# A change to a kernel

A Trainium2 kernel in Tile for eight cores. Each change is traced through the code before it is run; then its result is given, and at the end why.

## The inputs

From the reference program:

~~~python
D_MODEL = 1024
BATCH = 1
SEQ = 512
DEPTH = 2
GRID_W = 64
Q_BLOCK = 128
HEAD_DIM = 64
EPS = 1e-6
A_HEADS = 8
A_KV_HEADS = 2
A_GROUP = A_HEADS // A_KV_HEADS
A_WIDTH = A_HEADS * HEAD_DIM
A_KV_WIDTH = A_KV_HEADS * HEAD_DIM
ROPE_THETA = 10000.0
B_WIDTH = D_MODEL // 2
B_GROUPS = 8
CONV_WIDTH = 31
EVEN_IN = A_WIDTH + 2 * A_KV_WIDTH + 2 * B_WIDTH
EVEN_MIX = A_WIDTH + B_WIDTH
C_HEADS = 8
C_HEAD_DIM = D_MODEL // (2 * C_HEADS)
C_WIDTH = 2 * C_HEADS * C_HEAD_DIM
ODD_IN = 3 * C_WIDTH
REL_BUCKETS = 32
REL_MAX_DIST = 128
MOE_GROUPS = 4
MOE_PER_GROUP = 8
MOE_EXPERTS = MOE_GROUPS * MOE_PER_GROUP
MOE_TOPK = 2
MOE_HIDDEN = 512
MOE_BLOCK = 128
N_EVEN = (DEPTH + 1) // 2
N_ODD = DEPTH // 2
kernel_name = 'hybrid_gqa_conformer_diffattn_hmoe_encoder'
~~~

The reference program's inputs, by name, type and shape, before any split over the cores:

~~~text
x: bfloat16 [1, 512, 1024]
norm_mix: bfloat16 [2, 1024]
norm_ffn: bfloat16 [2, 1024]
norm_final: bfloat16 [1024]
ev_w_in: bfloat16 [1, 1024, 1792]
ev_q_norm: bfloat16 [1, 64]
ev_k_norm: bfloat16 [1, 64]
ev_conv_w: bfloat16 [1, 31, 512]
ev_conv_b: bfloat16 [1, 512]
ev_gn_g: bfloat16 [1, 512]
ev_gn_b: bfloat16 [1, 512]
ev_w_out: bfloat16 [1, 1024, 1024]
od_w_in: bfloat16 [1, 1024, 3072]
od_lam_q1: bfloat16 [1, 64]
od_lam_k1: bfloat16 [1, 64]
od_lam_q2: bfloat16 [1, 64]
od_lam_k2: bfloat16 [1, 64]
od_subln: bfloat16 [1, 128]
od_w_out: bfloat16 [1, 1024, 1024]
rel_bias: bfloat16 [32, 8]
moe_w_group: bfloat16 [2, 1024, 4]
moe_b_group: bfloat16 [2, 4]
moe_w_expert: bfloat16 [2, 1024, 32]
moe_b_expert: bfloat16 [2, 32]
moe_w1: bfloat16 [2, 32, 1024, 512]
moe_w3: bfloat16 [2, 32, 1024, 512]
moe_w2: bfloat16 [2, 32, 512, 1024]
~~~

## The kernel

This version passes the check below. Parts that the changes do not touch are left out, as marked.

~~~python
import math
import numpy as np
import concourse.bass as bass
from concourse import mybir
F32 = mybir.dt.float32
BF = mybir.dt.bfloat16
I32 = mybir.dt.int32
ALU = mybir.AluOpType
ACT = mybir.ActivationFunctionType
AX = mybir.AxisListType
ET = mybir.EngineType
GROUPS = [list(range(8))]
LAM_INIT = 0.8 - 0.6 * math.exp(-0.3)
def input_shard_spec():
    a8 = ("core_a", "core_b", "hbm")
    return {
        "rel_bias": (None, a8),
        "ev_conv_w": (None, None, a8),
        "ev_conv_b": (None, a8),
        "ev_gn_g": (None, a8),
        "ev_gn_b": (None, a8),
    }
def _bucket(rel):
    nb, max_exact = 16, 8
    ret = np.where(rel > 0, nb, 0)
    n = np.abs(rel)
    nf = np.maximum(n, 1).astype(np.float32)
    large = max_exact + (
        np.log(nf / np.float32(max_exact)) / np.float32(math.log(128 / max_exact)) * np.float32(nb - max_exact)
    ).astype(np.int32)
    large = np.minimum(large, nb - 1)
    return ret + np.where(n < max_exact, n, large)
def _constants():
# ... lines 34 to 44 left out
    cf[:, 256:288] = np.tile(64.0 * np.arange(4) + 1, 8)[None, :]
    cf[:, 288:352] = (p[:, None] % 64 == np.arange(64)[None, :]) - 1.0 / 64
    cf[:, 352:368] = np.tile(64 + 128.0 * np.arange(4), 4)[None, :]
# ... lines 48 to 65 left out
def kernel(tc, ins, outs):
    import ml_dtypes
    nc = tc.nc
    ins = {k: v[tuple(slice(None) for _ in v.shape)] for k, v in ins.items()}
    pin = [False]
    class Ordered:
        def __init__(self, eng):
            self.eng = eng
        def __getattr__(self, name):
            f = getattr(self.eng, name)
            if not pin[0] or not callable(f):
                return f
            def call(*a, **k):
                r = f(*a, **k)
                if isinstance(r, bass.BassInstruction):
                    tc.keep_in_program_order(r)
                return r
            return call
    V, S, T, P, D = (Ordered(e) for e in (nc.vector, nc.scalar, nc.tensor, nc.gpsimd, nc.sync))
# ... lines 85 to 90 left out
    bvec_d = nc.dram_tensor("bvec_scratch", [1, 1024], BF)
# ... lines 92 to 94 left out
    with contextlib.ExitStack() as es:
        cpool = es.enter_context(tc.tile_pool(name="consts", bufs=1))
        wpool = es.enter_context(tc.tile_pool(name="weights", bufs=1))
        sp = es.enter_context(tc.tile_pool(name="work", bufs=1))
        sm = es.enter_context(tc.tile_pool(name="small", bufs=1))
        s2p = es.enter_context(tc.tile_pool(name="mid", bufs=2))
        psp = es.enter_context(tc.psum_pool(name="ps", bufs=8))
        def ps(dt=F32):
            return psp.tile([128, 512 if dt == F32 else 1024], dt, tag="ps", name="ps")
        pin[0] = True
        rowa = cpool.tile([8, 128], BF, name="rowa")
        P.dma_start(out=rowa[:], in_=ins["norm_mix"][0:1].rearrange("l (k p) -> (l k) p", p=128))
        rowq = sp.tile([1, 128], BF, name="rowq")
        P.dma_start(out=rowq[:, 0:64], in_=ins["ev_q_norm"])
        P.dma_start(out=rowq[:, 64:128], in_=ins["ev_k_norm"])
        cB = cpool.tile([128, 896], BF, name="cB")
        D.dma_start(out=cB[:], in_=cb_d[:, :])
        win = ins["ev_w_in"][0].rearrange("(k p) n -> p k n", p=128)
        wz = wpool.tile([128, 8, 384], BF, tag="wz", name="wz")
        kvh = pid_sp // 4
        x = ins["x"]
        xf = sp.tile([128, 4, 1024], BF, tag="bigA", name="xf")
# ... lines 117 to 122 left out
        rope = sp.tile([128, 2, 4, 64], F32, tag="f1", name="rope")
        D.dma_start(out=rope[:].rearrange("p a c d -> p (a c d)"), in_=rope_d[:, :])
        cF = cpool.tile([128, 536], F32, name="cF")
# ... lines 126 to 128 left out
        rows = cpool.tile([36, 128], BF, name="rows")
        V.memset(rows[:], 0.0)
        cw2 = cpool.tile([16, 128], BF, name="cw2")
        V.memset(cw2[:], 0.0)
        rowp = sp.tile([1, 72], BF, name="rowp")
        rown = sp.tile([1, 1024], BF, tag="hT", name="rown")
        lamv = cpool.tile([1, 4, 64], BF, name="lamv")
        rbc = cpool.tile([32, 1], BF, name="rbc")
        ohs = sp.tile([32, 1024], BF, tag="oneT", name="ohs")
        wrb = sp.tile([128, 2, 8, 36], BF, tag="xb", name="wrb")
# ... lines 139 to 147 left out
        def after(inst, *deps):
            for d in deps:
                tc.add_manual_dep(inst.ins, d.ins.name,
                                  mybir.DependencyInfo(mybir.DependencyClass.Sync, mybir.DependencyReason.DATA),
                                  reason="dma window")
        chain = []
        def load(which, gate=()):
            for f in which:
                inst = f()
                after(inst, *gate)
                if len(chain) >= 2:
                    after(inst, chain[-2])
                chain.append(inst)
        def moe_tiles():
            return (wpool.tile([128, 4, 8, 512], BF, tag="w1", name="w1"),
                    wpool.tile([128, 4, 8, 512], BF, tag="w3", name="w3"),
                    wpool.tile([128, 4, 4, 1024], BF, tag="w2", name="w2"))
        def moe_loads(l, tiles):
            res = []
            for t, n in zip(tiles, ("moe_w1", "moe_w3", "moe_w2")):
                res.append([
                    (lambda t=t, n=n, g=g: D.dma_start(
                        out=t[:, g],
                        in_=ins[n][l, bass.ds(pid_sp + g * 8, 1)].rearrange("o (k p) n -> p (o k) n", p=128)))
                    for g in range(4)])
            return res
        wout = wpool.tile([128, 8, 1024], BF, tag="wout", name="wout")
# ... lines 175 to 179 left out
        xown = sp.tile([128, 512], BF, name="xown")
# ... lines 181 to 200 left out
        flip = [0]
        def evac(out, in_, scale=None):
            flip[0] ^= 1
            if flip[0]:
                if scale is None:
                    V.tensor_copy(out, in_)
                else:
                    V.tensor_scalar(out, in_, scale, None, ALU.mult)
            else:
                if scale is None:
                    S.copy(out, in_)
                else:
                    S.activation(out, in_, ACT.Copy, scale=scale)
        def rsq(ap):
            n = ap.free_size()
            mh = cF[:, 528:528 + n]
            if len(ap.shape) == 3:
                mh = mh.rearrange("p (a b) -> p a b", a=ap.shape[1])
            P.tensor_tensor(ap, ap, mh, ALU.pow)
        def rstd_of(xt):
            junk = sm.tile([128, 512], BF, name="junk")
            ss = sm.tile([128, 1], F32, name="ss")
            S.activation(junk[:], xt, ACT.Square, accum_out=ss[:])
            pq = ps()
            T.matmul(pq[:, 0:1], lhsT=cF[:, 128:256], rhs=ss[:], start=True, stop=True)
            r = sm.tile([128, 1], F32, name="rstd")
            V.tensor_scalar(r[:], pq[:, 0:1], 1e-6, None, ALU.add)
            rsq(r[:])
            return r
        def normalise(pn, pes, smes, ch):
            rse = s2p.tile([128, 1], F32, name="rse")
            V.reciprocal(rse[:], smes[ch][:])
            V.tensor_scalar(pn[:, ch, :], pes[ch][:], rse[:], None, ALU.mult)
        def exchange(dst, src, **kw):
            with tc.collective(replica_groups=GROUPS, shared_outs=[dst], sems=1) as cc:
                (r,) = cc.sems
                n = cc.remote_dma_broadcast_einops(dst, src, remote_sem=r, **kw)
                cc.wait_inc(r, 16, acquire=[dst])
        def warm(n):
            pw = ps()
            was, pin[0] = pin[0], True
            for _ in range(n):
                T.matmul(pw[:], lhsT=identB, rhs=cB[:, 0:512], start=True, stop=True)
            pin[0] = was
        def residual(pd, xres):
            T.matmul(pd[:], lhsT=identF if xres.dtype == F32 else identB, rhs=xres, start=True, stop=False)
        def out_proj(mix, wt, po, name, hook):
            for r in range(8):
                for dh in range(2):
                    mm = T.matmul(po[dh * 64:(dh + 1) * 64, :], lhsT=mix[:, r, :],
                                  rhs=wt[:, r, dh * 512:(dh + 1) * 512], start=False, stop=(r == 7))
                    if r == 0 and dh == 0:
                        hook(mm)
            xo = sp.tile([128, 512], F32, tag=name, name=name)
            V.tensor_copy(xo[:], po[:])
            return xo
        first_y = [None]
        def moe(l, x1, px1, weights, name, hook, extra=None):
# ... lines 259 to 263 left out
            xT = sp.tile([128, 4, 2, 2, 64], F32, tag="f2", name="xT")
# ... lines 265 to 267 left out
            msg = sp.tile([128, 512], BF, tag="msg", name="msg")
# ... lines 269 to 274 left out
            lg = sm.tile([128, 36], F32, name="lg")
            V.scalar_tensor_tensor(lg[:], plg[:, 0:36], r[:], gbc[:, l * 36:l * 36 + 36], ALU.mult, ALU.add)
            gm = sm.tile([128, 1], F32, name="gm")
            V.reduce_max(gm[:], lg[:, 0:4], axis=AX.X)
            oh = sm.tile([128, 4], F32, name="oh")
            V.tensor_scalar(oh[:], lg[:, 0:4], gm[:], 1.0, ALU.is_ge, ALU.subtract)
            em = sm.tile([128, 32], F32, name="em")
            V.scalar_tensor_tensor(em[:].rearrange("p (g i) -> p g i", g=4),
                                   oh[:].unsqueeze(2).to_broadcast([128, 4, 8]), 1e30,
                                   lg[:, 4:36].rearrange("p (g i) -> p g i", g=4), ALU.mult, ALU.add)
            m8 = sm.tile([128, 8], F32, name="m8")
            V.max(m8[:], em[:])
            nm = sm.tile([128, 2], F32, name="nm")
            V.tensor_scalar(nm[:, 0:1], m8[:, 0:1], -1.0, None, ALU.mult)
            V.tensor_scalar(nm[:, 1:2], gm[:], -1.0, None, ALU.mult)
            ee = sm.tile([128, 32], F32, name="ee")
            S.activation(ee[:], em[:], ACT.Exp, bias=nm[:, 0:1])
            ge = sm.tile([128, 4], F32, name="ge")
            gs = sm.tile([128, 1], F32, name="gs")
            S.activation(ge[:], lg[:, 0:4], ACT.Exp, bias=nm[:, 1:2], accum_out=gs[:])
            ex = sm.tile([128, 32], F32, name="ex")
            den = sm.tile([128, 1], F32, name="den")
            V.scalar_tensor_tensor(ex[:], em[:], m8[:, 1:2], ee[:], ALU.is_ge, ALU.mult, accum_out=den[:])
            dg = sm.tile([128, 1], F32, name="dg")
            V.tensor_tensor(dg[:], den[:], gs[:], ALU.mult)
            rd = sm.tile([128, 1], F32, name="rd")
            V.reciprocal(rd[:], dg[:])
            gmsg = sm.tile([128, 32], BF, name="gmsg")
            V.tensor_scalar(gmsg[:], ex[:], rd[:], None, ALU.mult)
            ev = sp.tile([128, 8, 512], BF, tag="bigB", name="ev")
            gev = sm.tile([128, 8, 32], BF, name="gev")
            with tc.collective(replica_groups=GROUPS, shared_outs=[ev[:], gev[:]], sems=2) as cc:
                ra, rb = cc.sems
                cc.remote_dma_broadcast_einops(ev[:], msg[:], remote_sem=ra, repeat="R p f -> S p R f")
                cc.remote_dma_broadcast_einops(gev[:], gmsg[:], remote_sem=rb, repeat="R p f -> S p R f")
                cc.wait_inc(rb, 16, acquire=[gev[:]])
                cc.wait_inc(ra, 16, acquire=[ev[:]])
            warm(12)
            if extra is not None:
                extra()
            gl = sm.tile([128, 8, 4], F32, name="gl")
# ... lines 316 to 318 left out
            M = sm.tile([128, 9, 4], BF, name="M")
            V.memset(M[:, 8, :], 0.0)
            V.tensor_scalar(M[:, 0:8, :], gl[:], 0.0, None, ALU.is_gt)
            gt = sm.tile([128, 8], BF, name="gt")
# ... lines 323 to 325 left out
            pv = pp[:, 0:36].rearrange("p (r e) -> p r e", e=4)
            T.matmul(pv, lhsT=cB[0:64, 512:640], rhs=M[0:64], start=True, stop=False)
            for R in range(8):
                T.matmul(pv[:, R + 1:9, :], lhsT=cB[0:64, 640:768],
                         rhs=M[0:64, R, :].unsqueeze(1).to_broadcast([64, 8 - R, 4]),
                         start=False, stop=(R == 7))
            rk = sm.tile([128, 9, 4], F32, name="rk")
            V.tensor_copy(rk[:], pv)
            t1 = sm.tile([128, 8, 4], F32, name="t1")
            V.scalar_tensor_tensor(t1[:], rk[:, 0:8, :], 64.0, M[:, 0:8, :], ALU.is_lt, ALU.mult)
            t2 = sm.tile([128, 8, 4], F32, name="t2")
            V.tensor_tensor(t2[:], rk[:, 0:8, :], cF[:, 256:288].rearrange("p (r e) -> p r e", e=4), ALU.add)
            t3 = sm.tile([128, 8, 4], F32, name="t3")
            V.tensor_tensor(t3[:], t1[:], t2[:], ALU.mult)
            slot = sm.tile([128, 8], F32, name="slot")
            V.reduce_sum(slot[:], t3[:], axis=AX.X)
            oneh = sp.tile([128, 8, 256], BF, tag="oneh", name="oneh")
            for R in range(8):
                V.tensor_scalar(oneh[:, R, :], cB[:, 256:512], slot[:, R:R + 1], None, ALU.is_equal)
            nr4 = sm.tile([128, 4, 4], F32, name="nr4")
            V.tensor_tensor(nr4[:], rk[:, 8, :].unsqueeze(2).to_broadcast([128, 4, 4]),
                            cF[:, 352:368].rearrange("p (e k) -> p e k", e=4), ALU.is_gt)
            nr = sm.tile([128, 4], F32, name="nr")
            V.reduce_sum(nr[:], nr4[:], axis=AX.X)
            cum = sm.tile([128, 5], F32, name="cum")
            V.memset(cum[:, 0:1], 0.0)
            for e in range(4):
                V.tensor_tensor(cum[:, e + 1:e + 2], cum[:, e:e + 1], nr[:, e:e + 1], ALU.add)
            bs = sm.tile([128, 4], F32, name="bs")
            V.tensor_scalar(bs[:], cum[:, 0:4], 128.0, -63.0, ALU.mult, ALU.add)
            o1 = sm.tile([128, 8, 4], F32, name="o1")
            V.scalar_tensor_tensor(o1[:], rk[:, 0:8, :], 64.0, M[:, 0:8, :], ALU.is_ge, ALU.mult)
            o2 = sm.tile([128, 8, 4], F32, name="o2")
            V.tensor_tensor(o2[:], rk[:, 0:8, :], bs[:].unsqueeze(1).to_broadcast([128, 8, 4]), ALU.add)
            V.tensor_tensor(o2[:], o2[:], o1[:], ALU.mult)
            ovs = sm.tile([128, 8], F32, name="ovs")
            V.reduce_sum(ovs[:], o2[:], axis=AX.X)
            ej = sm.tile([1, 8, 4], F32, name="ej")
            V.tensor_tensor(ej[:], cum[0:1, 1:5].unsqueeze(1).to_broadcast([1, 8, 4]),
                            cF[0:1, 368:400].rearrange("p (j e) -> p j e", e=4), ALU.is_le)
            ejs = sm.tile([1, 9], F32, name="ejs")
            V.reduce_sum(ejs[:, 0:8], ej[:], axis=AX.X)
            V.tensor_copy(ejs[:, 8:9], cum[0:1, 4:5])
            eji = sm.tile([1, 9], I32, name="eji")
            V.tensor_copy(eji[:], ejs[:])
            def gather(oh_t, n, xg):
                for c in range(4):
                    pgs = [ps(), ps()]
                    for R in range(8):
                        for dh in range(2):
                            h = slice(dh * 64, dh * 64 + 64)
                            T.matmul(pgs[dh][:, 0:n], lhsT=ev[h, R, c * 128:(c + 1) * 128], rhs=oh_t[h, R, :],
                                     start=(R == 0), stop=(R == 7))
                    for dh in range(2):
                        k = dh * 4 + c
                        evac(xg[:, k, :], pgs[dh][:, 0:n], scale=cols[:, 16 + l * 8 + k:17 + l * 8 + k])
            xg = sp.tile([128, 8, 256], BF, tag="xg", name="xg")
            gather(oneh, 256, xg)
            oneT = sp.tile([128, 2, 512], BF, tag="oneT", name="oneT")
            gsl = sm.tile([128, 2], F32, name="gsl")
            pgs_ = ps()
            for sc in range(2):
                po = ps(BF)
                for R in range(8):
                    T.transpose(po[:, R * 64:(R + 1) * 64], oneh[0:64, R, sc * 128:(sc + 1) * 128], identB[0:64, 0:64])
                evac(oneT[:, sc, :], po[:, 0:512])
                for R in range(8):
                    T.matmul(pgs_[:, sc:sc + 1], lhsT=oneh[0:64, R, sc * 128:(sc + 1) * 128], rhs=gt[0:64, R:R + 1],
                             start=(R == 0), stop=(R == 7))
            V.tensor_copy(gsl[:], pgs_[:, 0:2])
            def act_pair(hT, p1, p3, n):
                for o in range(0, n, 256):
                    q = slice(o, o + 256)
                    th = s2p.tile([128, 256], F32, tag="pe0", name="th")
                    S.activation(th[:], p1[:, q], ACT.Tanh, scale=0.5)
                    sg = s2p.tile([128, 256], F32, tag="pe1", name="sg")
                    V.scalar_tensor_tensor(sg[:], th[:], 1.0, p1[:, q], ALU.add, ALU.mult)
                    V.scalar_tensor_tensor(hT[:, q], sg[:], 0.5, p3[:, q], ALU.mult, ALU.mult)
            hT = sp.tile([128, 4, 4, 64], BF, tag="hT", name="hT")
            for e in range(4):
                ph = ps()
                for j, w in enumerate((w1, w3)):
                    for m in range(4):
                        for k in range(8):
                            T.matmul(ph[:, (j * 4 + m) * 64:(j * 4 + m + 1) * 64],
                                     lhsT=w[:, e, k, m * 128:(m + 1) * 128], rhs=xg[:, k, e * 64:(e + 1) * 64],
                                     start=(k == 0), stop=(k == 7))
                act_pair(hT[:, e].rearrange("p m s -> p (m s)"), ph[:, 0:256], ph[:, 256:512], 256)
            ysl = sp.tile([128, 2, 1024], BF, tag="ysl", name="ysl")
            for pr_ in range(2):
                for dh in range(2):
                    py = ps()
                    for m in range(4):
                        for q in range(2):
                            T.matmul(py[q * 64:(q + 1) * 64, :], lhsT=hT[:, pr_ * 2 + q, m, :],
                                     rhs=w2[:, pr_ * 2 + q, m, dh * 512:(dh + 1) * 512],
                                     start=(m == 0), stop=(m == 3))
                    evac(ysl[:, pr_, dh * 512:(dh + 1) * 512], py[:], scale=gsl[:, pr_:pr_ + 1])
            ysrc = sp.tile([128, 8, 512], BF, tag="bigA", name="ysrc")
            for s in range(8):
                pc_ = ps()
                for sc in range(2):
                    for dh in range(2):
                        T.matmul(pc_[dh * 64:(dh + 1) * 64, :], lhsT=oneT[:, sc, s * 64:(s + 1) * 64],
                                 rhs=ysl[:, sc, dh * 512:(dh + 1) * 512], start=(sc == 0), stop=(sc == 1))
                evac(ysrc[:, s, :], pc_[:])
            nrv = nc.values_load(eji[0:1, 8:9], min_val=0, max_val=8,
                                 skip_runtime_bounds_check_because="a core has at most 512 tokens over 4 experts")
            with tc.For_i(0, nrv, 1) as j:
                ee_ = nc.values_load(eji[0:1, bass.ds(j, 1)], engines=(ET.PE,), min_val=0, max_val=3,
                                     skip_runtime_bounds_check_because="expert index of a counted round")
                oho = sp.tile([128, 8, 128], BF, tag="oneh", name="oho")
                for R in range(8):
                    V.tensor_scalar(oho[:, R, :], cB[:, 256:384], ovs[:, R:R + 1], None, ALU.is_equal)
                V.tensor_scalar(ovs[:], ovs[:], -128.0, None, ALU.add)
                xo = sp.tile([128, 8, 128], BF, tag="xg", name="xo")
                gather(oho, 128, xo)
                ooT = sp.tile([128, 512], BF, tag="oneT", name="ooT")
                po = ps(BF)
                pgo = ps()
                for R in range(8):
                    T.transpose(po[:, R * 64:(R + 1) * 64], oho[0:64, R, :], identB[0:64, 0:64])
                evac(ooT[:], po[:, 0:512])
                for R in range(8):
                    T.matmul(pgo[:, 0:1], lhsT=oho[0:64, R, :], rhs=gt[0:64, R:R + 1], start=(R == 0), stop=(R == 7))
                gso = sm.tile([128, 1], F32, name="gso")
                V.tensor_copy(gso[:], pgo[:, 0:1])
                pht = [ps(), ps()]
                for jj, w in enumerate((w1, w3)):
                    for m in range(4):
                        for k in range(8):
                            T.matmul(pht[jj][:, m * 128:(m + 1) * 128],
                                     lhsT=w[:, bass.ds(ee_, 1), k, m * 128:(m + 1) * 128].rearrange("p o n -> p (o n)"),
                                     rhs=xo[:, k, :], start=(k == 0), stop=(k == 7))
                ho = sp.tile([128, 4, 128], BF, tag="hT", name="ho")
                act_pair(ho[:].rearrange("p m s -> p (m s)"), pht[0][:], pht[1][:], 512)
                yo = sp.tile([128, 1024], BF, tag="ysl", name="yo")
                for dh in range(2):
                    py = ps()
                    for m in range(4):
                        T.matmul(py[:], lhsT=ho[:, m, :],
                                 rhs=w2[:, bass.ds(ee_, 1), m, dh * 512:(dh + 1) * 512].rearrange("p o n -> p (o n)"),
                                 start=(m == 0), stop=(m == 3))
                    evac(yo[:, dh * 512:(dh + 1) * 512], py[:], scale=gso[:])
                for s in range(8):
                    pc_ = ps()
                    for dh in range(2):
                        T.matmul(pc_[dh * 64:(dh + 1) * 64, :], lhsT=ooT[:, s * 64:(s + 1) * 64],
                                 rhs=yo[:, dh * 512:(dh + 1) * 512], start=True, stop=True)
                    V.tensor_tensor(ysrc[:, s, :], ysrc[:, s, :], pc_[:], ALU.add)
            yrec = sp.tile([128, 8, 512], BF, tag="bigB", name="yrec")
            exchange(yrec[:], ysrc[:], rearrange="R p S f -> S p R f")
            psu = ps()
            residual(psu, x1[:])
            warm(12)
            for R in range(8):
                mm = T.matmul(psu[:], lhsT=identB, rhs=yrec[:, R, :], start=False, stop=(R == 7))
                if R == 0:
                    first_y[0] = mm
            return psu
        pin[0] = True
        pa = ps(BF)
        T.transpose(pa[:, 0:8], rowa[:], identB[0:8, 0:8])
        colA = cpool.tile([128, 8], F32, name="colA")
        V.tensor_copy(colA[:], pa[:, 0:8])
        pr = ps()
        T.matmul(pr[:, 0:128], lhsT=cB[0:1, 640:768], rhs=rowq[:], start=True, stop=True)
        gqk = cpool.tile([128, 128], F32, name="gqk")
        V.tensor_copy(gqk[:], pr[:, 0:128])
        wlo = sp.tile([128, 8, 128], BF, tag="xg", name="wlo")
        whi = sp.tile([128, 8, 320], BF, tag="oneh", name="whi")
        for k in range(8):
            S.activation(whi[:, k, 0:128], wz[:, k, 0:128], ACT.Copy, scale=colA[:, k:k + 1])
            V.scalar_tensor_tensor(wlo[:, k, :], wz[:, k, 0:128], colA[:, k:k + 1], whi[:, k, 0:128],
                                   ALU.mult, ALU.subtract)
        ss4 = sm.tile([128, 4], F32, name="ss4")
        junk4 = sp.tile([128, 1024], BF, tag="ysl", name="junk4")
        def square_x(ch):
            S.activation(junk4[:], xf[:, ch, :], ACT.Square, accum_out=ss4[:, ch:ch + 1])
        hT0 = sp.tile([128, 8, 512], BF, tag="bigB", name="hT0")
        for k in range(8):
# ... lines 507 to 509 left out
            if k == 7:
                S.copy(hT0[:, k, :], px[:, 0:512])
            else:
                V.tensor_copy(hT0[:, k, :], px[:, 0:512])
            if k in (1, 3, 5):
# ... lines 515 to 517 left out
        rg = cpool.tile([128, 4, 2, 64], F32, tag="rg", name="rg")
        rs = cpool.tile([128, 4, 2, 64], F32, name="rs")
# ... lines 520 to 533 left out
        for ch in range(4):
# ... lines 535 to 542 left out
        wcol = cpool.tile([128, 16], F32, name="wcol")
        V.tensor_scalar(wcol[:], pw_[:, 0:16], 0.5, None, ALU.mult)
        convw = cpool.tile([128, 16, 64], BF, tag="cw", name="convw")
# ... lines 546 to 552 left out
        rs4 = sm.tile([128, 4], F32, name="rs4")
        V.tensor_scalar(rs4[:], ss4[:], 1.0 / 1024, 1e-6, ALU.mult, ALU.add)
        ep4 = sm.tile([128, 4], F32, name="ep4")
        V.tensor_scalar(ep4[:], rs4[:], 1e-6, None, ALU.mult)
        rsq(rs4[:])
        prx = ps()
        for ch in range(4):
            T.matmul(prx[:, ch * 128:(ch + 1) * 128], lhsT=rs4[:, ch:ch + 1].to_broadcast([128, 128]), rhs=identF,
                     start=True, stop=True)
        warm(6)
        mixs = sp.tile([128, 512], BF, tag="mixs", name="mixs")
        hp = sp.tile([128, 544], BF, name="hp")
        P.memset(hp[:], 0.0)
        qk = sp.tile([128, 4, 5, 64], BF, tag="ysl", name="qk")
        vt = sp.tile([128, 4, 64], BF, name="vt")
        zs = [pz[:, 0:384].rearrange("p (c a d) -> p c a d", c=2, a=3) for pz in pzs]
        st = []
        def rope_a(g):
            z, c0 = zs[g], g * 2
            sq = sm.tile([128, 2, 2, 64], F32, tag="sq%d" % g, name="sq")
            S.activation(sq[:], z[:, :, 0:2, :], ACT.Square)
            s2 = sm.tile([128, 2, 2], F32, tag="s2%d" % g, name="s2")
            V.reduce_sum(s2[:], sq[:], axis=AX.X)
            rq = sm.tile([128, 2, 2], F32, tag="rq%d" % g, name="rq")
            V.scalar_tensor_tensor(rq[:], s2[:], 1.0 / 64, ep4[:, c0:c0 + 2].unsqueeze(2).to_broadcast([128, 2, 2]),
                                   ALU.mult, ALU.add)
            rsq(rq[:])
            st.append((sq, rq))
        def rope_b(g):
            z, c0 = zs[g], g * 2
            ta = sm.tile([128, 2, 2, 64], F32, tag="ta%d" % g, name="ta")
            V.tensor_tensor(ta[:], z[:, :, 0:2, :], rg[:, c0:c0 + 2], ALU.mult)
            tb = st[g][0]
            for c in range(2):
# ... lines 587 to 589 left out
                for s in range(2):
                    V.tensor_tensor(tv[:, :, s, :], zz[:, :, 1 - s, :], sv[:, :, s, :], ALU.mult)
            V.tensor_tensor(ta[:], ta[:], tb[:], ALU.add)
            return ta
        def rope_c(g, ta, between=None):
            c0 = g * 2
            V.tensor_tensor(ta[:], ta[:], st[g][1][:].unsqueeze(3).to_broadcast([128, 2, 2, 64]), ALU.mult)
            for (o, i) in ((0, 0), (2, 1)):
                S.copy(qk[:, c0:c0 + 2, o, :], ta[:, :, i, :])
            if between is not None:
                between()
            V.tensor_tensor(qk[:, c0:c0 + 2, 1:5:3, :], ta[:], qk[:, c0:c0 + 2, 0:3:2, :], ALU.subtract)
            S.copy(qk[:, c0:c0 + 2, 3, :], ta[:, :, 1, :])
        def vcopy(g):
            for c in range(2):
                S.activation(vt[:, g * 2 + c, :], zs[g][:, c, 2, :], ACT.Copy, scale=rs4[:, g * 2 + c:g * 2 + c + 1])
        qT = sp.tile([128, 3, 512], BF, tag="qkT", name="qT")
        def qk_transpose(g):
            for a in (1, 0, 2):
                m = 128 if a < 2 else 64
                px = ps(BF)
                for c in range(2):
                    T.transpose(px[0:m, c * 128:(c + 1) * 128],
                                qk[:, g * 2 + c, 2 * a:min(2 * a + 2, 5), :].rearrange("p a d -> p (a d)"), identB)
                (S.copy if a == 1 else V.tensor_copy)(qT[0:m, a, g * 256:(g + 1) * 256], px[0:m, 0:256])
        rope_a(0)
        t0_ = rope_b(0)
        rope_a(1)
        cols = cpool.tile([128, 36], F32, name="cols")
        V.tensor_copy(cols[:], pt[:, 0:36])
        gnh = cpool.tile([128, 2], F32, name="gnh")
# ... lines 621 to 623 left out
        agc = sp.tile([128, 512], F32, tag="f3", name="agc")
        S.copy(agc[:], pag[:])
        rx = sp.tile([128, 512], F32, tag="f2", name="rx")
        S.copy(rx[:], prx[:])
        P.tensor_tensor(agc[:], agc[:], rx[:], ALU.mult)
        vcopy(0)
        qk_transpose(0)
        warm(4)
        thg = sp.tile([64, 512], F32, tag="f1", name="thg")
        S.activation(thg[:], agc[64:128, :], ACT.Tanh, scale=0.5)
        def conv_in():
            V.scalar_tensor_tensor(hp[0:64, 15:527], thg[:], 1.0, agc[0:64, :], ALU.add, ALU.mult)
            P.tensor_copy(hp[64:128, 14:526], hp[0:64, 15:527])
        rope_c(1, t1_, conv_in)
        qk_transpose(1)
        vcopy(1)
        pc = ps()
        T.matmul(pc[64:128, 0:1], lhsT=cF[64:128, 288:352], rhs=cols[64:128, 35:36], start=True, stop=True)
        pT = sp.tile([128, 4, 512], BF, tag="xg", name="pT")
        pn = sp.tile([128, 4, 512], BF, tag="oneh", name="pn")
        pSs = []
        for ch in range(4):
            pS = ps()
            T.matmul(pS[:], lhsT=qT[:, 0, ch * 128:(ch + 1) * 128], rhs=qT[:, 1, :], start=True, stop=False)
            T.matmul(pS[:], lhsT=qT[0:64, 0, ch * 128:(ch + 1) * 128], rhs=qT[0:64, 2, :], start=False, stop=True)
            pSs.append(pS)
        H = slice(64, 128)
        cbc = cpool.tile([128, 1], F32, name="cbc")
        V.tensor_copy(cbc[64:128, :], pc[64:128, 0:1])
        H = slice(64, 128)
        pcv = ps()
        for j in range(16):
            T.matmul(pcv[H, :], lhsT=convw[:, j, :], rhs=hp[:, 2 * j:2 * j + 512], start=(j == 0), stop=(j == 15))
        po = ps()
        def attend(ch, eng):
            px = ps(BF)
            for kc in range(4):
                T.transpose(px[:, kc * 128:(kc + 1) * 128], pn[:, ch, kc * 128:(kc + 1) * 128], identB)
            eng(pT[:, ch, :], px[:, 0:512])
            for kc in range(4):
                T.matmul(po[0:64, ch * 128:(ch + 1) * 128], lhsT=vt[:, kc, :], rhs=pT[:, ch, kc * 128:(kc + 1) * 128],
                         start=(kc == 0), stop=(kc == 3))
        pes, smes = [], []
        hc = sp.tile([128, 512], F32, tag="f2", name="hc")
        sqc = sp.tile([128, 512], BF, tag="sqc", name="sqc")
        rcv = sm.tile([128, 4], F32, name="rcv")
        pvr = ps()
        prb = ps()
        for ch in range(5):
            if ch < 4:
                mx = s2p.tile([128, 1], F32, name="mx")
                V.reduce_max(mx[:], pSs[ch][:], axis=AX.X)
                nmx = s2p.tile([128, 1], F32, name="nmx")
                V.tensor_scalar(nmx[:], mx[:], -0.125, None, ALU.mult)
                pe = s2p.tile([128, 512], BF, tag="pe0", name="pe")
                sme = s2p.tile([128, 1], F32, name="sme")
                S.activation(pe[:], pSs[ch][:], ACT.Exp, bias=nmx[:], scale=0.125, accum_out=sme[:])
                pes.append(pe)
                smes.append(sme)
            if ch == 3:
                S.activation(sqc[H, :], pcv[H, :], ACT.Square, bias=cbc[H, :])
                for c in range(4):
                    T.matmul(pvr[:, c:c + 1], lhsT=sqc[H, c * 128:(c + 1) * 128], rhs=cB[H, 768:769],
                             start=True, stop=True)
            if ch:
                normalise(pn, pes, smes, ch - 1)
            if ch == 4:
                V.tensor_scalar(rcv[:], pvr[:, 0:4], 1e-5, None, ALU.add)
                rsq(rcv[:])
                S.activation(hc[H, :], pcv[H, :], ACT.Identity, bias=cbc[H, :])
            if ch:
                attend(ch - 1, V.tensor_copy if ch == 4 else S.copy)
        for ch in range(4):
            T.matmul(prb[H, ch * 128:(ch + 1) * 128], lhsT=rcv[:, ch:ch + 1].to_broadcast([128, 64]), rhs=identF,
                     start=True, stop=True)
        rv = sp.tile([128, 512], F32, tag="f3", name="rv")
        V.scalar_tensor_tensor(hc[H, :], hc[H, :], gnh[H, 0:1], prb[H, :], ALU.mult, ALU.mult)
        S.activation(rv[H, :], hc[H, :], ACT.Tanh, bias=gnh[H, 1:2])
        V.tensor_scalar(hc[H, :], hc[H, :], gnh[H, 1:2], None, ALU.add)
        S.copy(mixs[0:64, :], po[0:64, :])
        V.scalar_tensor_tensor(mixs[H, :], rv[H, :], 1.0, hc[H, :], ALU.add, ALU.mult)
        po_ = ps()
        residual(po_, xown[:])
        warm(12)
        pin[0] = False
        mix = sp.tile([128, 8, 64], BF, tag="mix", name="mix")
        exchange(mix[:], mixs[:].rearrange("p (s t) -> p s t", s=8), rearrange="R p S t -> S p R t")
        gbc = cpool.tile([128, 72], F32, name="gbc")
        pr2 = ps()
        T.matmul(pr2[:, 0:72], lhsT=cB[0:1, 640:768], rhs=rowp[:], start=True, stop=True)
        V.tensor_copy(gbc[:], pr2[:, 0:72])
        wr = cpool.tile([128, 2, 8, 36], F32, name="wr")
# ... lines 716 to 718 left out
        def w1hook(mm):
            load([l1_[3], l3_[3]], gate=(mm,))
        def w2hook(mm):
            load(l2_
                 + [lambda i=i: D.dma_start(out=wod[:, :, i * 128:(i + 1) * 128],
                                            in_=wodd[:, :, bass.ds(pid_sp * 128 + i * 1024, 128)]) for i in range(3)]
                 , gate=(mm,))
        late = {}
        def late_constants():
            bv = sp.tile([1, 1024], BF, tag="qkT", name="bv")
            for i in range(2):
                pb = ps()
                T.matmul(pb[0:1, :], lhsT=rbc[:], rhs=ohs[:, i * 512:(i + 1) * 512], start=True, stop=True)
                S.copy(bv[:, i * 512:(i + 1) * 512], pb[0:1, :])
            P.dma_start(out=bvec_d[:, :], in_=bv[:])
            lp = sm.tile([1, 2, 64], F32, name="lp")
            V.tensor_tensor(lp[:], lamv[:, 0:4:2, :], lamv[:, 1:4:2, :], ALU.mult)
            ls = sm.tile([1, 2], F32, name="ls")
            V.reduce_sum(ls[:], lp[:], axis=AX.X)
            le = sm.tile([1, 2], F32, name="le")
            S.activation(le[:], ls[:], ACT.Exp)
            nl = sm.tile([1, 1], F32, name="nl")
            V.scalar_tensor_tensor(nl[:], le[:, 1:2], -LAM_INIT, le[:, 0:1], ALU.add, ALU.subtract)
            pl = ps()
            T.matmul(pl[:, 0:1], lhsT=cF[0:1, 400:528], rhs=nl[:], start=True, stop=True)
            nlam = cpool.tile([128, 1], F32, name="nlam")
            V.tensor_copy(nlam[:], pl[:, 0:1])
            gfin = cpool.tile([128, 512], F32, tag="rg", name="gfin")
            pg = ps()
            for dh in range(2):
                T.matmul(pg[dh * 64:(dh + 1) * 64, :], lhsT=cB[0:1, 640:704],
                         rhs=rown[:, dh * 512:512 + dh * 512], start=True, stop=True)
            S.copy(gfin[:], pg[:])
            toep = cpool.tile([128, 896], BF, tag="cw", name="toep")
            bsrc = bvec_d[:, :]
            P.dma_start(out=toep[:], in_=bass.AP(bsrc.tensor, 0, [[1, 128], [1, 896]]))
            late.update(toep=toep, nlam=nlam, gfin=gfin)
        x1 = out_proj(mix, wout, po_, "x1", w1hook)
        wod = wpool.tile([128, 8, 384], BF, tag="wz", name="wod")
        wodd = ins["od_w_in"][0].rearrange("(k p) n -> p k n", p=128)
        wout1 = wpool.tile([128, 8, 1024], BF, tag="wout", name="wout1")
        px2 = moe(0, x1, po_, moe_w, "x2", w2hook, late_constants)
        moe_w1 = moe_tiles()
        m1_, m3_, m2_ = moe_loads(1, moe_w1)
        x2 = sp.tile([128, 512], F32, tag="x2", name="x2")
# ... lines 764 to 768 left out
        xb = sp.tile([128, 512], BF, tag="xb", name="xb")
# ... lines 770 to 773 left out
        hsrc = sp.tile([128, 4, 2, 64], BF, name="hsrc")
# ... lines 775 to 777 left out
        hall = sp.tile([128, 8, 512], BF, tag="bigA", name="hall")
        exchange(hall[:], hsrc[:].rearrange("p c h t -> p (c h t)"), repeat="R p f -> S p R f")
        h5 = hall[:].rearrange("p r (k t) -> p r k t", k=8)
        def wk(k, i):
            c, dh = k // 2, k % 2
            return wod[:, dh * 4 + c, i * 128:(i + 1) * 128]
        pin[0] = True
        warm(12)
        qkT = sp.tile([128, 2, 512], BF, tag="qkT", name="qkT")
        for i in range(2):
            pz = ps()
            for k in range(8):
                mm = T.matmul(pz[:].rearrange("p (r t) -> p r t", r=8), lhsT=wk(k, i), rhs=h5[:, :, k, :],
                              start=(k == 0), stop=(k == 7))
                if i == 0 and k == 0:
                    load([m1_[0], m3_[0], m1_[1], m3_[1], m1_[2], m3_[2], m1_[3]], gate=(mm,))
            (S.copy if i == 0 else V.tensor_copy)(qkT[:, i, :], pz[:])
        pSs = {}
        def scores(ch):
            pSs[ch] = [ps(), ps()]
            for c in range(2):
                h = slice(c * 64, c * 64 + 64)
                T.matmul(pSs[ch][c][:], lhsT=qkT[h, 0, ch * 128:(ch + 1) * 128], rhs=qkT[h, 1, :],
                         start=True, stop=False)
            for c in range(2):
                T.matmul(pSs[ch][c][:], lhsT=cB[:, 128:256], rhs=late["toep"][:, 384 - 128 * ch:896 - 128 * ch],
                         start=False, stop=True)
        scores(0)
        scores(1)
        vd = sp.tile([128, 4, 128], BF, name="vd")
        pvv = ps()
        for c4 in range(4):
            for k in range(8):
                for q in range(2):
                    T.matmul(pvv[q * 64:(q + 1) * 64, c4 * 128:(c4 + 1) * 128], lhsT=h5[:, c4 * 2 + q, k, :],
                             rhs=wk(k, 2), start=(k == 0), stop=(k == 7))
        pT = sp.tile([128, 4, 512], BF, tag="xg", name="pT1")
        pn = sp.tile([128, 4, 512], BF, tag="oneh", name="pn1")
        on = sp.tile([128, 4, 128], BF, tag="sqc", name="on")
        sqj = sp.tile([128, 128], F32, tag="f3", name="sqj")
        mixs1 = sp.tile([128, 512], BF, tag="mixs", name="mixs1")
        w4 = {}
        scal = sm.tile([128, 64], F32, name="scal")
        def small(key):
            w4[key] = scal[:, len(w4):len(w4) + 1]
            return w4[key]
        def maxes(ch):
            for c in range(2):
                V.reduce_max(small(("mx", ch, c)), pSs[ch][c][:], axis=AX.X)
            for c in range(2):
                V.tensor_scalar(small(("nm", ch, c)), w4["mx", ch, c], -0.125, None, ALU.mult)
        pes = {}
        def expo(ch, c):
            pes[ch, c] = s2p.tile([128, 512], BF, tag="pe%d" % c, name="pe")
            S.activation(pes[ch, c][:], pSs[ch][c][:], ACT.Exp, bias=w4["nm", ch, c], scale=0.125,
                         accum_out=small(("se", ch, c)))
        def ratio(ch):
            V.reciprocal(small(("re", ch, 1)), w4["se", ch, 1])
            V.scalar_tensor_tensor(small(("ra", ch, 1)), w4["re", ch, 1], late["nlam"][:], w4["se", ch, 0],
                                   ALU.mult, ALU.mult)
            V.reciprocal(small(("re", ch, 0)), w4["se", ch, 0])
        def combine(ch):
            S.activation(pes[ch, 1][:], pes[ch, 1][:], ACT.Copy, scale=w4["ra", ch, 1])
            (V if ch == 3 else P).tensor_tensor(pn[:, ch, :], pes[ch, 0][:], pes[ch, 1][:], ALU.add)
        def attend1(ch, eng):
            px = ps(BF)
            for kc in range(4):
                T.transpose(px[:, kc * 128:(kc + 1) * 128], pn[:, ch, kc * 128:(kc + 1) * 128], identB)
            eng(pT[:, ch, :], px[:, 0:512])
            for kc in range(4):
                T.matmul(poo[:, ch * 128:(ch + 1) * 128], lhsT=pT[:, ch, kc * 128:(kc + 1) * 128], rhs=vd[:, kc, :],
                         start=(kc == 0), stop=(kc == 3))
        def subln(ch):
            o = poo[:, ch * 128:(ch + 1) * 128]
            S.activation(sqj[:], o, ACT.Square, scale=w4["re", ch, 0], accum_out=small(("ss", ch, 0)))
            V.tensor_scalar(small(("sv", ch, 0)), w4["ss", ch, 0], 1.0 / 128, 1e-5, ALU.mult, ALU.add)
            rsq(w4["sv", ch, 0])
        def subln2(ch):
            o = poo[:, ch * 128:(ch + 1) * 128]
            V.tensor_scalar(on[:, ch, :], o, w4["sv", ch, 0], w4["re", ch, 0], ALU.mult, ALU.mult)
            T.transpose(pot[:, ch * 128:(ch + 1) * 128], on[:, ch, :], identB)
        maxes(0)
        expo(0, 0)
        expo(0, 1)
        S.copy(vd[:].rearrange("p c d -> p (c d)"), pvv[:])
        scores(2)
        maxes(1)
        ratio(0)
        expo(1, 0)
        combine(0)
        expo(1, 1)
        maxes(2)
        ratio(1)
        scores(3)
        poo = ps()
        attend1(0, V.tensor_copy)
        expo(2, 0)
        combine(1)
        expo(2, 1)
        maxes(3)
        ratio(2)
        attend1(1, V.tensor_copy)
        subln(0)
        expo(3, 0)
        combine(2)
        expo(3, 1)
        pot = ps(BF)
        subln2(0)
        subln(1)
        ratio(3)
        combine(3)
        attend1(2, S.copy)
        subln2(1)
        subln(2)
        attend1(3, V.tensor_copy)
        subln2(2)
        subln(3)
        subln2(3)
        V.tensor_scalar(mixs1[:], pot[:, 0:512], cols[:, 32:33], 1.0 - LAM_INIT, ALU.mult, ALU.mult)
        po1 = ps()
        residual(po1, x2[:])
        warm(8)
        pin[0] = False
        mix1 = sp.tile([128, 8, 64], BF, tag="mix", name="mix1")
        exchange(mix1[:], mixs1[:].rearrange("p (s t) -> p s t", s=8), rearrange="R p S t -> S p R t")
        x3 = out_proj(mix1, wout1, po1, "x1", lambda mm: load([m3_[3], m2_[0]], gate=(mm,)))
        px4 = moe(1, x3, po1, moe_w1, "x2", lambda mm: load(m2_[1:], gate=(mm,)))
        r = rstd_of(px4[:])
        fo = sp.tile([128, 512], BF, tag="xb", name="fo")
        V.scalar_tensor_tensor(fo[:], px4[:], r[:], late["gfin"][:], ALU.mult, ALU.mult)
        fall = sp.tile([128, 8, 512], BF, tag="bigA", name="fall")
# ... lines 909 to 913 left out
~~~

## The check

Each version is built for the chip and then run in the instruction-level simulator with its race detector on. The run must end, and the outputs must be finite and agree with the reference within bounds. A version can fail by a data race, a semaphore race, a deadlock, NaN or inf, wrong values, a read of memory that it has not written, or a refusal by the build. The simulator fills memory that was never written with NaN and refuses most reads of bytes that still belong to an earlier tile. Tile gives a tile its slot at its first write; tiles of one tag take their slots in the order in which the code first writes them, while other ready work may be reordered; a deadlock over slots is found when the kernel is built.

## Change 1, to the kernel above

~~~diff
--- before.py
+++ after.py
@@ -368,7 +368,7 @@
             V.tensor_copy(ejs[:, 8:9], cum[0:1, 4:5])
             eji = sm.tile([1, 9], I32, name="eji")
             V.tensor_copy(eji[:], ejs[:])
-            def gather(oh_t, n, xg):
+            def gather(oh_t, n, xg, ps=ps):
                 for c in range(4):
                     pgs = [ps(), ps()]
                     for R in range(8):
@@ -429,8 +429,16 @@
                         T.matmul(pc_[dh * 64:(dh + 1) * 64, :], lhsT=oneT[:, sc, s * 64:(s + 1) * 64],
                                  rhs=ysl[:, sc, dh * 512:(dh + 1) * 512], start=(sc == 0), stop=(sc == 1))
                 evac(ysrc[:, s, :], pc_[:])
+            psu = ps()
+            residual(psu, x1[:])
             nrv = nc.values_load(eji[0:1, 8:9], min_val=0, max_val=8,
                                  skip_runtime_bounds_check_because="a core has at most 512 tokens over 4 experts")
+            lbf = ps(BF)
+            lbanks = [ps() for _ in range(6)]
+            turn = [0]
+            def lps():
+                turn[0] += 1
+                return lbanks[turn[0] % 6]
             with tc.For_i(0, nrv, 1) as j:
                 ee_ = nc.values_load(eji[0:1, bass.ds(j, 1)], engines=(ET.PE,), min_val=0, max_val=3,
                                      skip_runtime_bounds_check_because="expert index of a counted round")
@@ -439,10 +447,10 @@
                     V.tensor_scalar(oho[:, R, :], cB[:, 256:384], ovs[:, R:R + 1], None, ALU.is_equal)
                 V.tensor_scalar(ovs[:], ovs[:], -128.0, None, ALU.add)
                 xo = sp.tile([128, 8, 128], BF, tag="xg", name="xo")
-                gather(oho, 128, xo)
+                gather(oho, 128, xo, lps)
                 ooT = sp.tile([128, 512], BF, tag="oneT", name="ooT")
-                po = ps(BF)
-                pgo = ps()
+                po = lbf
+                pgo = lps()
                 for R in range(8):
                     T.transpose(po[:, R * 64:(R + 1) * 64], oho[0:64, R, :], identB[0:64, 0:64])
                 evac(ooT[:], po[:, 0:512])
@@ -450,7 +458,7 @@
                     T.matmul(pgo[:, 0:1], lhsT=oho[0:64, R, :], rhs=gt[0:64, R:R + 1], start=(R == 0), stop=(R == 7))
                 gso = sm.tile([128, 1], F32, name="gso")
                 V.tensor_copy(gso[:], pgo[:, 0:1])
-                pht = [ps(), ps()]
+                pht = [lps(), lps()]
                 for jj, w in enumerate((w1, w3)):
                     for m in range(4):
                         for k in range(8):
@@ -461,23 +469,20 @@
                 act_pair(ho[:].rearrange("p m s -> p (m s)"), pht[0][:], pht[1][:], 512)
                 yo = sp.tile([128, 1024], BF, tag="ysl", name="yo")
                 for dh in range(2):
-                    py = ps()
+                    py = lps()
                     for m in range(4):
                         T.matmul(py[:], lhsT=ho[:, m, :],
                                  rhs=w2[:, bass.ds(ee_, 1), m, dh * 512:(dh + 1) * 512].rearrange("p o n -> p (o n)"),
                                  start=(m == 0), stop=(m == 3))
                     evac(yo[:, dh * 512:(dh + 1) * 512], py[:], scale=gso[:])
                 for s in range(8):
-                    pc_ = ps()
+                    pc_ = lps()
                     for dh in range(2):
                         T.matmul(pc_[dh * 64:(dh + 1) * 64, :], lhsT=ooT[:, s * 64:(s + 1) * 64],
                                  rhs=yo[:, dh * 512:(dh + 1) * 512], start=True, stop=True)
                     V.tensor_tensor(ysrc[:, s, :], ysrc[:, s, :], pc_[:], ALU.add)
             yrec = sp.tile([128, 8, 512], BF, tag="bigB", name="yrec")
             exchange(yrec[:], ysrc[:], rearrange="R p S f -> S p R f")
-            psu = ps()
-            residual(psu, x1[:])
-            warm(12)
             for R in range(8):
                 mm = T.matmul(psu[:], lhsT=identB, rhs=yrec[:, R, :], start=False, stop=(R == 7))
                 if R == 0:
@@ -680,19 +685,18 @@
                 S.activation(pe[:], pSs[ch][:], ACT.Exp, bias=nmx[:], scale=0.125, accum_out=sme[:])
                 pes.append(pe)
                 smes.append(sme)
-            if ch == 3:
-                S.activation(sqc[H, :], pcv[H, :], ACT.Square, bias=cbc[H, :])
-                for c in range(4):
-                    T.matmul(pvr[:, c:c + 1], lhsT=sqc[H, c * 128:(c + 1) * 128], rhs=cB[H, 768:769],
-                             start=True, stop=True)
             if ch:
                 normalise(pn, pes, smes, ch - 1)
-            if ch == 4:
-                V.tensor_scalar(rcv[:], pvr[:, 0:4], 1e-5, None, ALU.add)
-                rsq(rcv[:])
-                S.activation(hc[H, :], pcv[H, :], ACT.Identity, bias=cbc[H, :])
-            if ch:
-                attend(ch - 1, V.tensor_copy if ch == 4 else S.copy)
+        S.activation(sqc[H, :], pcv[H, :], ACT.Square, bias=cbc[H, :])
+        attend(0, V.tensor_copy)
+        for c in range(4):
+            T.matmul(pvr[:, c:c + 1], lhsT=sqc[H, c * 128:(c + 1) * 128], rhs=cB[H, 768:769], start=True, stop=True)
+        V.tensor_scalar(rcv[:], pvr[:, 0:4], 1e-5, None, ALU.add)
+        rsq(rcv[:])
+        attend(1, S.copy)
+        S.activation(hc[H, :], pcv[H, :], ACT.Identity, bias=cbc[H, :])
+        attend(2, V.tensor_copy)
+        attend(3, V.tensor_copy)
         for ch in range(4):
             T.matmul(prb[H, ch * 128:(ch + 1) * 128], lhsT=rcv[:, ch:ch + 1].to_broadcast([128, 64]), rhs=identF,
                      start=True, stop=True)
@@ -804,6 +808,7 @@
                          start=False, stop=True)
         scores(0)
         scores(1)
+        scores(2)
         vd = sp.tile([128, 4, 128], BF, name="vd")
         pvv = ps()
         for c4 in range(4):
@@ -837,7 +842,7 @@
                                    ALU.mult, ALU.mult)
             V.reciprocal(small(("re", ch, 0)), w4["se", ch, 0])
         def combine(ch):
-            S.activation(pes[ch, 1][:], pes[ch, 1][:], ACT.Copy, scale=w4["ra", ch, 1])
+            V.tensor_scalar(pes[ch, 1][:], pes[ch, 1][:], w4["ra", ch, 1], None, ALU.mult)
             (V if ch == 3 else P).tensor_tensor(pn[:, ch, :], pes[ch, 0][:], pes[ch, 1][:], ALU.add)
         def attend1(ch, eng):
             px = ps(BF)
@@ -859,39 +864,38 @@
         maxes(0)
         expo(0, 0)
         expo(0, 1)
-        S.copy(vd[:].rearrange("p c d -> p (c d)"), pvv[:])
-        scores(2)
         maxes(1)
         ratio(0)
+        combine(0)
         expo(1, 0)
-        combine(0)
         expo(1, 1)
+        S.copy(vd[:].rearrange("p c d -> p (c d)"), pvv[:])
         maxes(2)
         ratio(1)
+        combine(1)
+        poo = ps()
+        expo(2, 0)
+        expo(2, 1)
+        attend1(0, S.copy)
         scores(3)
-        poo = ps()
-        attend1(0, V.tensor_copy)
-        expo(2, 0)
-        combine(1)
-        expo(2, 1)
         maxes(3)
         ratio(2)
+        combine(2)
         attend1(1, V.tensor_copy)
+        expo(3, 0)
+        expo(3, 1)
         subln(0)
-        expo(3, 0)
-        combine(2)
-        expo(3, 1)
-        pot = ps(BF)
-        subln2(0)
+        attend1(2, S.copy)
         subln(1)
         ratio(3)
         combine(3)
-        attend1(2, S.copy)
+        pot = ps(BF)
+        subln2(0)
         subln2(1)
+        attend1(3, V.tensor_copy)
         subln(2)
-        attend1(3, V.tensor_copy)
+        subln(3)
         subln2(2)
-        subln(3)
         subln2(3)
         V.tensor_scalar(mixs1[:], pot[:, 0:512], cols[:, 32:33], 1.0 - LAM_INIT, ALU.mult, ALU.mult)
         po1 = ps()
~~~

### Trace

1. Hunks in order.
 - `gather` gains a parameter `ps=ps`.
 - `psu` and `residual(psu, x1[:])` move ahead of the overflow loop. `lbf` and six `lbanks` are created outside the loop (tag "ps", 8 slots of one bank each).
 - Loop users of `ps()` take `lps()` or `lbf`.
 - The old `psu`, `residual` and `warm(12)` after `exchange` go.
 - Layer-0 attention: the conv statistics and the `attend` calls leave the `ch` loop (tiles `sqc`, `pvr`, `rcv`, `hc`, `po`).
 - Layer-1 attention: `scores(2)` moves up, the scaling in `combine` moves from ScalarE to VectorE, and calls are reordered (tags pe0, pe1, "ps").

2. Names in `moe`. Does `ps=ps` resolve? The default is evaluated in `moe`, which never assigns `ps`, so it binds the kernel's `ps`. The pre-loop call `gather(oneh, 256, xg)` keeps it; the loop passes `lps`. `po = lbf` rebinds a local whose earlier tile has been evacuated.

3. Bank rotation by hand. `turn` is 1 at the first call. Gather: c=0 gives lbanks 1,2; c=1 gives 3,4; c=2 gives 5,0; c=3 gives 1,2. `pgo` is 3, `pht` 4 and 5, `py` 0 and 1. `pc_` for s=0..7 is 2,3,4,5,0,1,2,3. That is 21 calls, so all six tiles are written in the body. The Python body is traced once, so each run-time trip uses these same banks.

4. Does any bank get a new value while its old one is needed? Bank 1 at c=3 follows the `evac` of c=0's bank 1. Bank 3 for `pgo` follows the c=1 evacuation. Bank 4 for `pht[0]` follows c=1 too. Bank 0 for `py` follows c=2, bank 1 for the second `py` follows c=3. `pc_` s=2 and s=3 take 4 and 5 after `act_pair` has read both halves, earlier in the code; s=4 and s=5 take 0 and 1 after the `yo` evacuations. Each tile is one object, so Tile sees the write-after-read and orders it. Between trips stands the default back edge, a full drain and barrier.

5. Written bits in the loop. Every group opens with `start=True`. `pht` runs four column groups in one bank, but m is outside k, so one closes before the next opens. `pgs[0]` and `pgs[1]` interleave but lie in two banks. `pc_` opens its two groups at partitions 0 and 64, different quadrants, and the Trainium skill's PSUM page states that on trn2 a zero region is one bank by the quadrants written. No partial sum is lost.

6. Does `psu` survive its wait? `residual` writes it with `start=True, stop=False`; the closing matmuls add with `start=False` after `exchange`. Between them all PSUM work goes to other tiles, and a live tile shares its bank with none. The bits of that bank stay set, so the eight additions accumulate onto x1. `warm(12)` wrote only its own tile, which nobody reads; no wait goes with it.

7. Slot count at the loop. `psu` 1, `lbf` 1, `lbanks` 6: exactly 8. Is any other "ps" tile alive? `pgs_` is read into `gsl`, each `py` and `pc_` is evacuated, `pp`'s counts are copied to `rk`, and the `late_constants` banks shown are all copied out. `px1` is handed to `moe`; the lines that would read it (259 to 274) are partly left out, but no printed line after them names it. So the eight claims need only finished readers. The body makes no other claim on the tag. After the loop only `psu` is needed; the seven others end with their last accessor, the s=7 add at the latest.

8. Zero trips: can `nrv` = 0 make a read of unwritten bytes? `lbanks` and `lbf` are read only in the body, after a write there. `psu` is written outside. On a later trip `lbf` columns 0:512 are rewritten by the transposes before `evac(ooT[:], po[:, 0:512])`. Nothing stale is taken.

9. Layer-0 attention. The loop over `ch` now holds only maxima, exponentials and `normalise`. Tag pe0 has two slots: the first write of `pe` at ch=2 needs `pe` 0 released, and `normalise(…, 0)` stands at ch=1. At ch=3 `normalise(1)` was at ch=2. At ch=4 `normalise(3)` completes `pn`, so `attend(0)` to `attend(3)` read written rows. Banks before: four `pSs` plus `pcv`; all `pSs` readers are then past. New first writes run px, `po`, `pvr`, px, px, px, `prb`: well below 8 at once.

10. Could the pinned orders there wait in a ring? TensorE: px0 transposes, `po` for ch 0, the `pvr` matmuls, px1. VectorE: px0 copy, then `rcv`. ScalarE: `sqc`, px1 copy, `hc`. px0 needs `pn`; the `po` matmuls need the VectorE copy; `pvr` needs `sqc`, issued after the exponentials; `rcv` needs `pvr`. Every edge points back in code order. `rcv` is raised by `rsq` before the `prb` matmuls, and `hc` is written before its product with `prb[H, :]`.

11. Layer-1 banks. Three `scores` give 6, `pvv` makes 7, since both `pz` are copied out first. Then px of `attend1(0)` is the eighth, and `poo` comes next: by then `expo(0,*)` and `expo(1,*)` have read four `pSs` banks, and `S.copy(vd…, pvv[:])` has freed another. `scores(3)` needs two: free. `pot` comes after `attend1(2)`, with space. No ring: `expo(2,0)` needs `pes[0,0]` free, and `combine(0)` precedes it; `expo(3,0)` needs `pes[1,0]`, and `combine(1)` precedes it.

12. Order of values. `combine(ch)` follows `ratio(ch)` for 0 to 3, so "ra" exists. `attend1(0)` needs `vd`, copied before `expo(2,0)`. `poo = ps()` stands before `attend1(0)`, `pot` before `subln2(0)`. `subln(0)`, `subln(1)`, `subln(2)`, `subln(3)` each follow their `attend1` and precede their `subln2`. `scal` uses 11 columns per chunk, 44 of 64. A later `start=True` in `poo` clears bits, not the finished data being read.

13. The new VectorE multiply: bf16 SBUF in and out with an FP32 [128,1] scalar from `scal`, which the Trainium skill's VectorE page allows. Input and output are the same bytes element for element, so no shifted overlap arises. The following add on GpSimd reads SBUF only, and Tile orders it behind the multiply.

14. Weighing. Names, rotation, bits, slots and engine orders all close. The riskiest new access is the write of `lbanks`, made outside `For_i` and first written inside it, with all eight banks claimed; the evacuations before the loop and the single claim per bank in the body close it. What remains open is how the builder places a slot whose tile is created outside the loop. The forecast is a pass.

Verdict before the run: it passes the check (chance of passing: 79 in 100).

### Result

The version passed the check.

## Why change 1 passed

A near version deadlocked:

~~~text
concourse.bass_interp.DeadlockException: Deadlock detected!
Tile yrec_1578 (needed by I-1579, InstRemoteDMABroadcastHostgenTriggerAnt from kernel.py::235) is waiting for a slot of tag 'bigB' of pool 'work' (bufs=1); all of that tag's slots are held by ev_710.
Tile ps_1354 (needed by I-1328, BassTileLoopBlock from kernel.py::436) is waiting for a slot of tag 'ps' (without tag= or offset=, a tile's tag is its name) of pool 'ps' (bufs=8); only 1 of that tag's slots is held (by ps_1319), but this control-flow block can't start until as many are free as its body uses.
If the tiles on a line above must be live at the same time, raise bufs= for their tag or give some of them another tag.
[cut]
~~~

From that version to this one:

~~~diff
--- before.py
+++ after.py
@@ -369,5 +369,5 @@
             eji = sm.tile([1, 9], I32, name="eji")
             V.tensor_copy(eji[:], ejs[:])
-            def gather(oh_t, n, xg):
+            def gather(oh_t, n, xg, ps=ps):
                 for c in range(4):
                     pgs = [ps(), ps()]
@@ -434,4 +434,10 @@
             nrv = nc.values_load(eji[0:1, 8:9], min_val=0, max_val=8,
                                  skip_runtime_bounds_check_because="a core has at most 512 tokens over 4 experts")
+            lbf = ps(BF)
+            lbanks = [ps() for _ in range(6)]
+            turn = [0]
+            def lps():
+                turn[0] += 1
+                return lbanks[turn[0] % 6]
             with tc.For_i(0, nrv, 1) as j:
                 ee_ = nc.values_load(eji[0:1, bass.ds(j, 1)], engines=(ET.PE,), min_val=0, max_val=3,
@@ -442,8 +448,8 @@
                 V.tensor_scalar(ovs[:], ovs[:], -128.0, None, ALU.add)
                 xo = sp.tile([128, 8, 128], BF, tag="xg", name="xo")
-                gather(oho, 128, xo)
+                gather(oho, 128, xo, lps)
                 ooT = sp.tile([128, 512], BF, tag="oneT", name="ooT")
-                po = ps(BF)
-                pgo = ps()
+                po = lbf
+                pgo = lps()
                 for R in range(8):
                     T.transpose(po[:, R * 64:(R + 1) * 64], oho[0:64, R, :], identB[0:64, 0:64])
@@ -453,5 +459,5 @@
                 gso = sm.tile([128, 1], F32, name="gso")
                 V.tensor_copy(gso[:], pgo[:, 0:1])
-                pht = [ps(), ps()]
+                pht = [lps(), lps()]
                 for jj, w in enumerate((w1, w3)):
                     for m in range(4):
@@ -464,5 +470,5 @@
                 yo = sp.tile([128, 1024], BF, tag="ysl", name="yo")
                 for dh in range(2):
-                    py = ps()
+                    py = lps()
                     for m in range(4):
                         T.matmul(py[:], lhsT=ho[:, m, :],
@@ -471,5 +477,5 @@
                     evac(yo[:, dh * 512:(dh + 1) * 512], py[:], scale=gso[:])
                 for s in range(8):
-                    pc_ = ps()
+                    pc_ = lps()
                     for dh in range(2):
                         T.matmul(pc_[dh * 64:(dh + 1) * 64, :], lhsT=ooT[:, s * 64:(s + 1) * 64],
~~~

The tightest place is the tag "ps" around `tc.For_i`. `psu` now takes a bank before the loop and gives it up only after the matmuls on `yrec[:, R, :]`. `yrec` shares tag `bigB` (one slot) with `ev`, and `gather` in the loop reads `ev`. So `psu` cannot be freed before the loop has run.

The near version still called `ps()` in the body: 8 tiles in `gather`, then `po`, `pgo`, two `pht`, two `py` and eight `pc_`, 22 in all over 8 slots. The message states the deciding rule: a control-flow block "can't start until as many are free as its body uses". One slot was held by `ps_1319`, which is `psu`: in the printed code no other tile of the tag is written before the loop and used after it. Only seven were free and the body uses all eight, so the loop waited for it. `yrec_1578` waited for `ev_710`, closing the ring.

Here `lbf = ps(BF)` and `lbanks = [ps() for _ in range(6)]` stand outside the block. The body turns over the six `lbanks` through `lps()` and uses `lbf` directly; these 7 plus `psu` are 8, which is `bufs=8`. The loop needs no slot that only its own end can free. Reuse inside is safe because each bank's earlier value is evacuated before its next write in the code, and Tile orders that.

The trace in hindsight. The forecast was right. Step 7 decided it: "exactly 8", with no further claim by the body. It did not follow the ring that this count prevents: `psu` waits for `yrec`, `yrec` for `ev`, `ev` for the loop.

Step 9 is false in "holds only maxima, exponentials and `normalise`": the loop also keeps the `nmx` multiply by -0.125. Step 13 is false for chunk 3 in "The following add on GpSimd": `(V if ch == 3 else P)` puts that add on VectorE, and Tile orders it behind the multiply all the same. The other counts hold on recounting: 21 `lps()` calls, the bank sequence, and 44 of 64 `scal` columns.

Step 7 on `px1`, and step 2 in "never assigns", rest partly on left-out lines. The result settles step 14's doubt for the build: tiles created outside the loop and first written inside it are accepted. Chip behaviour was not run.

To carry over. When a PSUM tile is made live across a Tile loop, check whether its release depends on the loop having ended, and count the slots that the body claims plus those held outside against `bufs`.
